# A change to a kernel

A Trainium2 kernel in Tile. Each change is traced through the code before it is run; then its result is given, and at the end why.

## The inputs

From the reference program:

~~~python
D_MODEL = 1024
BATCH = 1
SEQ = 256
DEPTH = 2
N_A = (DEPTH + 1) // 2
N_B = DEPTH // 2
HEAD_DIM = 64
A_GROUPS = 3
A_HEADS_PER_GROUP = 5
A_HEADS = A_GROUPS * A_HEADS_PER_GROUP
A_WIDTH = A_HEADS * HEAD_DIM
DILATED_PATTERNS = ((128, 1), (512, 4), (2048, 16))
QUERY_BLOCK = 128
ROT_DIM = HEAD_DIM // 4
ROPE_THETA = 500000.0
NEG_INF = -1e30
CHUNK = 128
GMLP_HALF = 2 * D_MODEL
GMLP_GROUPS = 8
N_EXPERT_GROUPS = 4
EXPERTS_PER_GROUP = 4
N_EXPERTS = N_EXPERT_GROUPS * EXPERTS_PER_GROUP
TOP_K_INNER = 2
D_EXPERT = 256
EPS = 1e-6
kernel_name = "hybrid_dilated_attn_gmlp_hmoe_encoder"
_drawn_inputs = setup_inputs
def setup_inputs(seed: int = 0) -> dict:
    key = jax.random.key(seed)
    ks = jax.random.split(key, 24)
    f32 = jnp.float32
    def nrm(k, shape, fan_in, s=1.0):
        return jax.random.normal(k, shape, f32) * (s * fan_in ** -0.5)
    def gain(k, shape):
        return 1.0 + 0.02 * jax.random.normal(k, shape, f32)
    D = D_MODEL
    return {
        "x": jax.random.normal(ks[0], (BATCH, SEQ, D), f32),
        "c": jax.random.normal(ks[1], (BATCH, D), f32),
        "norm_mix": gain(ks[2], (DEPTH, D)),
        "norm_ffn": gain(ks[3], (DEPTH, D)),
        "w_ada": nrm(ks[4], (DEPTH, D, 6 * D), D, 0.5),
        "b_ada": 0.01 * jax.random.normal(ks[5], (DEPTH, 6 * D), f32),
        "a_w_qkv": nrm(ks[6], (N_A, D, 3 * A_WIDTH), D),
        "a_w_o": nrm(ks[7], (N_A, A_WIDTH, D), A_WIDTH),
        "b_w_in": nrm(ks[8], (N_B, D, 2 * GMLP_HALF), D),
        "b_v_gain": gain(ks[9], (N_B, GMLP_HALF)),
        "b_w_s": nrm(ks[10], (N_B, GMLP_GROUPS, CHUNK, CHUNK), CHUNK),
        "b_b_s": 1.0 + 0.01 * jax.random.normal(ks[11], (N_B, GMLP_GROUPS, CHUNK), f32),
        "b_w_o": nrm(ks[12], (N_B, GMLP_HALF, D), GMLP_HALF),
        "r_w_group": nrm(ks[13], (DEPTH, D, N_EXPERT_GROUPS), D),
        "r_b_group": 0.01 * jax.random.normal(ks[14], (DEPTH, N_EXPERT_GROUPS), f32),
        "r_w_expert": nrm(ks[15], (DEPTH, N_EXPERT_GROUPS, D, EXPERTS_PER_GROUP), D),
        "r_b_expert": 0.01 * jax.random.normal(ks[16], (DEPTH, N_EXPERT_GROUPS, EXPERTS_PER_GROUP), f32),
        "e_w_gate": nrm(ks[17], (DEPTH, N_EXPERTS, D, D_EXPERT), D),
        "e_w_up": nrm(ks[18], (DEPTH, N_EXPERTS, D, D_EXPERT), D),
        "e_w_down": nrm(ks[19], (DEPTH, N_EXPERTS, D_EXPERT, D), D_EXPERT),
        "final_norm": gain(ks[20], (D,)),
    }
def setup_inputs(seed=0):
    import zlib
    import numpy as np
    out = dict(_drawn_inputs(seed))
    spreads = {}
    factors = {'norm_mix': 4.728,
     'norm_ffn': 3.771,
     'b_ada': 2.864,
     'b_v_gain': 8.0,
     'b_b_s': 8.0,
     'r_b_group': 5.013,
     'r_b_expert': 8.0,
     'final_norm': 2.951}
    for name, (base, spread) in spreads.items():
        noise = np.random.default_rng([zlib.crc32(name.encode()), seed]).standard_normal(out[name].shape)
        drawn = base * np.exp(spread * noise) if base else spread * noise
        out[name] = __import__('jax').numpy.asarray(drawn.astype(out[name].dtype))
    for name, factor in factors.items():
        out[name] = (out[name] * factor).astype(out[name].dtype)
    return out
~~~

## The kernel

This version passes the check below. Parts that the changes do not touch are left out, as marked.

~~~python
from contextlib import ExitStack
import concourse.bass as bass
import concourse.tile as tile
from concourse import mybir
from concourse._compat import with_exitstack
F32 = mybir.dt.float32
F32R = mybir.dt.float32r
BF16 = mybir.dt.bfloat16
I32 = mybir.dt.int32
U32 = mybir.dt.uint32
AF = mybir.ActivationFunctionType
OP = mybir.AluOpType
AX = mybir.AxisListType
PSUM = bass.MemoryType.PSUM
P = 128
D = 1024
T = 256
DC = D // P
NB = T // P
NH = 15
HD = 64
NE = 16
CAP = 32
SL = 2 * CAP
NEG = -1e30
EPS = 1e-6
W8, W4, K1 = 18, 8, 8
W2 = 8
F_Y = (4, 0, 0, 0)
RG = 0
I_LN = 1
W3 = 2
QA = 1
A_B = ((3, 0, 0, 0), (0, 0, 0, 0))
A_C = (1, 4, 6)
LB = 0
A_G = (1, 2, 1, 1, 1)
A_J = (1, 2, 3, 4, 5, 6, 7)
A_V, A_S, A_O = (3, 4, 6, 7), (0, 1, 1, 1, 1, 1, 1, 1, 1, 1, 1, 1, 1), (0, 0, 0, 1, 1, 1, 1, 1)
A_E = ((0, 0, 0, 0, 0, 0, 0, 0), (0, 0, 0, 0, 0, 0, 0, 0))
ON_PE = (tuple(range(12, 24)), tuple(range(0, 8)))
C_ID, C_IOTA, C_I16, C_G16, C_COS, C_SIN, C_FOLD, C_N = 0, 128, 160, 176, 192, 208, 224, 256
K_B, K_NORM, K_VG, K_C, K_S, K_N = 0, 96, 128, 144, 152, 160
@with_exitstack
def encoder(ctx: ExitStack, tc: tile.TileContext, a: dict, out: bass.AP, dbg=None):
    nc = tc.nc
    ctx.enter_context(tc.manual_schedule())
    const = ctx.enter_context(tc.tile_pool(name="const", bufs=1))
    w8 = ctx.enter_context(tc.tile_pool(name="w8", bufs=W8))
    w4 = ctx.enter_context(tc.tile_pool(name="w4", bufs=W4))
    k1 = ctx.enter_context(tc.tile_pool(name="k1", bufs=K1))
    sm = ctx.enter_context(tc.tile_pool(name="sm", bufs=3))
    ps = ctx.enter_context(tc.tile_pool(name="ps", bufs=1, space=PSUM))
    def big(name, shape=(P, 2048), dt=F32):
        return w8.tile(list(shape), dt, name=name, tag="w8")
    def mid(name, shape=(P, D), dt=F32):
        return w4.tile(list(shape), dt, name=name, tag="w4")
    def small(name, shape=(P, T), dt=F32):
        return k1.tile(list(shape), dt, name=name, tag="k1")
    def warm(n):
        p = bank("warm")
        for _ in range(n):
            mm(p, zeros.to_broadcast([P, P]), zeros.to_broadcast([P, 512]), start=True, stop=True)
    def load(name, src, shape=(P, 2048)):
        t = big(name, shape)
        nc.sync.dma_start(t, src)
        return t
    def bank(name, shape=(P, 512)):
        return ps.tile(list(shape), F32, name=name, tag="b", bufs=4)
    def bank2(name, shape=(P, 1024)):
        return ps.tile(list(shape), F32, name=name, tag="s", bufs=2)
    mm = nc.tensor.matmul
    V, S, G = nc.vector, nc.scalar, nc.gpsimd
    def rows(src, n):
        return bass.AP(tensor=src.tensor, offset=src.offset, ap=[[0, P], [1, n]])
    X = [const.tile([P, D], F32, name=f"X{b}") for b in range(NB)]
    cact = const.tile([P, D], F32, name="cact")
    cz = const.tile([P, DC, 37], F32, name="cz")
    G.memset(cz, 0.0)
    cst = const.tile([P, C_N], F32, name="cst")
    cols = const.tile([P, K_N], F32, name="cols")
    nc.sync.dma_start(cols, a["cols"])
    nc.sync.dma_start(cst, a["cst"][:, 0:C_N])
    trif = small("trif", (P, P))
    nc.sync.dma_start(trif, a["cst"][:, C_N:C_N + P])
    for b in range(NB):
        nc.sync.dma_start(X[b], a["x"][b * P:(b + 1) * P, :])
    rb = const.tile([P, 48], F32, name="rb")
    ident = cst[:, C_ID:C_ID + P]
    iota = cst[:, C_IOTA:C_IOTA + CAP]
    junk = const.tile([P, 512], BF16, name="junk")
    nhalf = const.tile([P, 1], F32, name="nhalf")
    G.memset(nhalf, -0.5)
    tri = const.tile([P, P], BF16, name="tri")
    G.tensor_copy(tri, trif)
    ones = const.tile([P, 1], BF16, name="ones")
    G.memset(ones, 1.0)
    zeros = const.tile([P, 1], BF16, name="zeros")
    G.memset(zeros, 0.0)
    sg = [const.tile([P, NB, 2, SL], F32, name=f"sg{i}") for i in range(2)]
    for t in sg:
        G.memset(t, 0.0)
    sx = const.tile([P, NB, 2, SL], F32R, name="sx")
    G.memset(sx.bitcast(F32), 0.0)
    modc = [const.tile([P, 48], F32, name=f"modc{l}") for l in range(2)]
    GS = {}
    FN, fin = [], []
    ada_next = [0]
    gt = {}
    def ada_cols(l, i):
        if i < 8:
            return (i, 8 + i)
        if i < 12:
            return (16 + 2 * (i - 8), 17 + 2 * (i - 8))
        if i < 20:
            return (24 + i - 12, 32 + i - 12)
        return (40 + 2 * (i - 20), 41 + 2 * (i - 20))
    def gains(l, f, j0, j1):
        if (l, f) not in GS:
            GS[l, f] = (const.tile([P, DC], F32, name=f"G{l}{f}"), const.tile([P, DC], F32, name=f"B{l}{f}"))
        g, b = GS[l, f]
        sh, sc = (24, 32) if f else (0, 8)
        kb = K_B + 48 * l
        kn = K_NORM + 16 * l + 8 * f
        for j in [slice(j0, j1)]:
            o = lambda base: slice(base + j0, base + j1)
            V.tensor_tensor(g[:, j], modc[l][:, o(sc)], cols[:, o(kb + sc)], op=OP.add)
            V.scalar_tensor_tensor(g[:, j], g[:, j], 1.0, cols[:, o(kn)], op0=OP.add, op1=OP.mult)
            V.tensor_tensor(b[:, j], modc[l][:, o(sh)], cols[:, o(kb + sh)], op=OP.add)
    def row_gate(l, f):
        ada_upto(24 * l + (24 if f else 12))
        c0 = 40 if f else 16
        col = sm.tile([P, DC], F32, name="gcol")
        V.tensor_tensor(col, modc[l][:, c0:c0 + 8], cols[:, K_B + 48 * l + c0:K_B + 48 * l + c0 + 8], op=OP.add)
        g = mid("gt")
        row_of(g, col)
        gt[l, f] = g
    def row_of(out, col):
        for h in range(2):
            p = bank("pgt", (P, 4, P))
            for j in range(4):
                nc.tensor.transpose(p[:, j, :], col[:, 4 * h + j:4 * h + j + 1].to_broadcast([P, P]), ident)
            S.activation(out[:, h * 512:(h + 1) * 512], p.rearrange("p a b -> p (a b)"), AF.Copy)
    ada_wait = []
    def ada_load(n):
        for _ in range(n):
            l, i = divmod(ada_next[0], 24)
            ada_next[0] += 1
            ada_wait.append((l, i, load("wada", a["w_ada"][l, i])))
    def ada(n, ahead=0):
        for _ in range(n):
            if not ada_wait:
                ada_load(1)
            l, i, w = ada_wait.pop(0)
            if i in ON_PE[l]:
                ada_mm(l, i, w)
            else:
                ada_tile(l, i, w)
                if i == 19:
                    gains(l, 1, 0, 8)
        if ahead > len(ada_wait):
            ada_load(ahead - len(ada_wait))
    acc, rows_done = {}, []
    def ada_mm(l, i, w):
        i0, i1 = ON_PE[l][0], ON_PE[l][-1]
        if i == i0:
            acc[l] = bank("pada")
        e = 5 - (i - i0) // 2
        for q in range(4):
            k = 4 * (i % 2) + q
            mm(acc[l][q * 32:(q + 1) * 32, :], cz[:, k, e:e + 32], w[:, q * 512:(q + 1) * 512], start=(i == i0),
               stop=(i == i1), skip_group_check=True)
        if i == i1:
            t = mid("arow", (P, 512))
            S.activation(t, acc[l], AF.Copy)
            rows_done.append((l, i0 // 2, (i1 + 1 - i0) // 2, t))
    def ada_close():
        while rows_done:
            l, r0, n, t = rows_done.pop(0)
            p = bank("pcol", (P, 4, n))
            for q in range(4):
                mm(p[:, q, :], t[:, q * P:(q + 1) * P], cst[:, C_FOLD:C_FOLD + n], start=True, stop=True)
            V.tensor_copy(modc[l][:, 4 * r0:4 * (r0 + n)].rearrange("p (r q) -> p q r", q=4), p)
            gains(l, 0 if r0 == 0 else 1, 0, 8)
    def ada_tile(l, i, w):
        for h, c in enumerate(ada_cols(l, i)):
            V.scalar_tensor_tensor(w[:, h * D:(h + 1) * D], w[:, h * D:(h + 1) * D], 1.0, cact, op0=OP.mult, op1=OP.mult,
                                   accum_out=modc[l][:, c:c + 1])
    def ada_upto(n):
        while ada_next[0] - len(ada_wait) < n:
            ada(1)
        ada_close()
    def square(src, n, ss):
        S.activation(junk, src[:, n * 512:(n + 1) * 512], AF.Square, scale=1.0 / 32.0,
                     accum_out=ss[:, n:n + 1])
    def rstd(ss):
        V.scalar_tensor_tensor(ss[:, 2:3], ss[:, 0:1], EPS, ss[:, 1:2], op0=OP.add, op1=OP.add)
        r = sm.tile([P, 1], F32, name="rstd")
        G.tensor_tensor(r, ss[:, 2:3], nhalf, op=OP.pow)
        return r
    def sums():
        return [sm.tile([P, 3], F32, name="ss") for b in range(NB)]
    def turn_x(xT, b, h, eng):
        p = bank("ptr", (P, 4, P))
        for j in range(4):
            nc.tensor.transpose(p[:, j, :], X[b][:, (4 * h + j) * P:(4 * h + j + 1) * P], ident)
        o = xT[:, 4 * h:4 * h + 4, b * P:(b + 1) * P]
        if eng is S:
            S.activation(o, p, AF.Copy)
        else:
            eng.tensor_copy(o, p)
    def turn_all(squares=True):
        xT = big("xT", (P, DC, T))
        for h in range(2):
            for b in range(NB):
                turn_x(xT, b, h, V if h == squares else S)
                if squares and h == 0:
                    square(X[b], 1, fin[b])
        return xT, [rstd(fin[b]) for b in range(NB)]
    def row_scale(rs):
        p = bank("prs", (P, T))
        for b in range(NB):
            nc.tensor.transpose(p[:, b * P:(b + 1) * P], rs[b].to_broadcast([P, P]), ident)
        r = small("rsr")
        V.tensor_copy(r, p)
        return r
    def natural(x):
        return x.rearrange("p (m r) -> p r m", r=2)
    def parity(x):
        return x.rearrange("p (r m) -> p r m", r=2)
    def modulate(l, j, xT, rsr, hx, w, n, done=None):
        g, bb = GS[l, 0]
        t = small("hj")
        if l:
            V.scalar_tensor_tensor(t, xT[:, j, :], g[:, j:j + 1], rsr, op0=OP.mult, op1=OP.mult)
        else:
            V.scalar_tensor_tensor(parity(t), natural(xT[:, j, :]), g[:, j:j + 1], natural(rsr), op0=OP.mult,
                                   op1=OP.mult)
        fresh = not done
        if fresh:
            done = mid("whi", dt=F32R), mid("wlo", dt=F32R)
            S.activation(done[0][:, :n], w, AF.Copy)
        S.activation(hx[0][:, j, :], t, AF.Identity, bias=bb[:, j:j + 1])
        V.scalar_tensor_tensor(hx[1][:, j, :], t, bb[:, j:j + 1], hx[0][:, j, :].bitcast(F32), op0=OP.add,
                               op1=OP.subtract)
        if fresh:
            V.tensor_tensor(done[1][:, :n], w, done[0][:, :n].bitcast(F32), op=OP.subtract)
        return [done]
    def split(w, n, m=P):
        hi, lo = mid("whi", dt=F32R), mid("wlo", dt=F32R)
        S.activation(hi[:m, :n], w, AF.Copy)
        V.tensor_tensor(lo[:m, :n], w, hi[:m, :n].bitcast(F32), op=OP.subtract)
        return hi, lo
    def residual(y, g, b, n):
        sl = slice(n * 512, (n + 1) * 512)
        t = mid("rt", (P, 512))
        V.tensor_tensor(t, y[:, sl], g[:, sl], op=OP.mult)
        V.tensor_tensor(X[b][:, sl], X[b][:, sl], t, op=OP.add)
        if (b, n) == (0, 0):
            fin[:] = sums()
        if n == 0:
            square(X[b], n, fin[b])
    RT = {}
    def router_load(l):
        RT[l] = small("wr", (P, DC, 32))
        nc.sync.dma_start(RT[l], a["w_r"][l])
    def router_prep(l):
        ada_upto(24 * l + 20)
        g, bb = GS[l, 1]
        wr = RT[l]
        wg = const.tile([P, DC, 32], F32, name="wg", tag="wg", bufs=1)
        V.tensor_tensor(wg, wr, g[:, :, None].to_broadcast([P, DC, 32]), op=OP.mult)
        p = bank("plb", (P, 24))
        for k in range(DC):
            mm(p, bb[:, k:k + 1].to_broadcast([P, P]), wr[:, k, 0:24], start=(k == 0), stop=(k == 7))
        lb = sm.tile([P, 24], F32, name="lb", bufs=1)
        V.tensor_tensor(lb, p, rb[:, 24 * l:24 * l + 24], op=OP.add)
        RT[l] = (wg, lb)
    def three(x, w):
        return ((x[0], w[0]), (x[1], w[0]), (x[0], w[1]))
    WTS = {}
    def weights(l, p, part):
        w = WTS.setdefault((l, p), {})
        if part not in w and p < 8:
            w[part] = True
            if part < 2:
                for e in range(2):
                    w[e, part] = load("wgu", a["e_gu"][l, 2 * p + e, part])
            else:
                for e in range(2):
                    w[2, e] = load("wdn", a["e_dn"][l, 2 * p + e], (P, 2, D))
    def attention():
        csil = sm.tile([P, DC], F32, name="csil", bufs=1)
# ... lines 294 to 312 left out
        def acc(b, n):
            return pq[b, n][:, :480] if n < 2 else pk[b][:, (n - 2) * 512:(n - 2) * 512 + 480]
        def project(o, j, w):
            for b in range(NB):
                for i, (x_, w_) in enumerate(three(hx, w)):
                    for n in range(2):
                        mm(o(b, n), x_[:, j, b * P:(b + 1) * P], w_[:, n * 480:(n + 1) * 480],
                           start=(j == 0 and i == 0), stop=(j == 7 and i == 2))
        for j in range(DC):
            if j:
                wa[j] = load("wada", a["w_ada"][0, j])
            w = load("wqk", a["w_qk"][j], (P, 1920))
            if j:
                ada_tile(0, j, wa[j])
            gains(0, 0, j, j + 1)
            ws = modulate(0, j, xT, rsr, hx, w[:, 0:960], 960)
            ws.append(split(w[:, 960:1920], 960))
            for u in range(2):
                project(lambda b, n: acc(b, 2 * u + n), j, ws[u])
        ada_next[0] = DC
        wv = {0: load("wv", a["w_v"][0], (P, 2, 960))}
        vs = {0: split(wv[0][:, 0, :], 960)}
        QK = [big("QK", (P, 30, HD)) for b in range(NB)]
# ... lines 336 to 344 left out
        VV = big("VV", (P, NB, 960))
        QT = [big("QT", (P, 8, T)) for _ in range(2)]
        def rope(b):
            r1, r2 = QK[b][:, :, 0:8], QK[b][:, :, 8:16]
            cos = cst[:, None, C_COS + 8 * b:C_COS + 8 * b + 8].to_broadcast([P, 30, 8])
            sin = cst[:, None, C_SIN + 8 * b:C_SIN + 8 * b + 8].to_broadcast([P, 30, 8])
            t = mid("rope", (P, 4, 30, 8))
            V.tensor_tensor(t[:, 0], r1, cos, op=OP.mult)
            V.tensor_tensor(t[:, 1], r2, sin, op=OP.mult)
            V.tensor_tensor(t[:, 2], r2, cos, op=OP.mult)
            V.tensor_tensor(t[:, 3], r1, sin, op=OP.mult)
            V.tensor_tensor(r1, t[:, 0], t[:, 1], op=OP.subtract)
            V.tensor_tensor(r2, t[:, 2], t[:, 3], op=OP.add)
        def turn_qk(b, u):
            p = bank2("pT", (P, 8, P))
            for c in range(8):
                w = P if c < 7 else HD
                src = QK[b].rearrange("p h d -> p (h d)")[:, u * 960 + c * P:u * 960 + c * P + w]
                nc.tensor.transpose(p[:w, c, :], src, ident)
            sl = slice(b * P, (b + 1) * P)
            S.activation(QT[u][:, 0:7, sl], p[:, 0:7, :], AF.Copy)
            V.tensor_copy(QT[u][:HD, 7, sl], p[:HD, 7, :])
        pav, PT, prob, tot = {}, {}, {}, {}
        mask = []
        def score(s):
            h, qb = divmod(s, 2)
            p = bank2("pS")
            own = slice(qb * P, (qb + 1) * P)
            for g, (c0, keys) in enumerate(((128, slice(0, T)), (512, own), (384, own))):
                i = 3 * h + g
                r = slice((i % 2) * HD, (i % 2) * HD + HD)
                mm(p[:, c0:c0 + keys.stop - keys.start], QT[0][r, i // 2, own], QT[1][r, i // 2, keys],
                   start=True, stop=True)
            return p
        def soften(s, p):
            e = mid("prob", (P, 512))
            mn = sm.tile([P, 1], F32, name="mn")
            V.tensor_tensor_reduce(e, p[:, 128:640], mask[0][:, s % 2, :], -0.125, -NEG, OP.add, OP.min, mn)
            tot[s] = sm.tile([P, 1], F32, name="tot")
            S.activation(e, e, AF.Exp, bias=mn, scale=-1.0, accum_out=tot[s])
            prob[s] = e
        def normalise(s):
            ri = sm.tile([P, 1], F32, name="ri")
            V.reciprocal(ri, tot.pop(s))
            V.tensor_scalar_mul(prob[s], prob[s], ri)
        def turn(s):
            h, qb = divmod(s, 2)
            if qb == 0:
                PT[h] = PT[h - 1] if h % 2 else big("PT", (P, 2, 4, T))
            e = prob.pop(s)
            p = bank("pP", (P, 4, P))
            for c in range(4):
                nc.tensor.transpose(p[:, c, :], e[:, c * P:(c + 1) * P], ident)
            S.activation(PT[h][:, h % 2, :, qb * P:(qb + 1) * P], p, AF.Copy)
        def values(h):
            for g in range(3):
                i = 3 * h + g
                c = i // 2
                if i % 2 == 0:
                    pav[c] = bank("pav", (P, T))
                r = slice((i % 2) * HD, (i % 2) * HD + HD)
                for kb in range(NB):
                    v = VV[:, kb, i * HD:(i + 1) * HD]
                    if g == 0:
                        mm(pav[c][r, :], v, PT[h][:, h % 2, kb, :], start=(kb == 0), stop=(kb == NB - 1),
                           skip_group_check=True)
                    else:
                        own = slice(kb * P, (kb + 1) * P)
                        mm(pav[c][r, own], v, PT[h][:, h % 2, 4 - g, own], start=(kb == 0), stop=True,
                           skip_group_check=True)
                if i % 2 == 1 or i == NH - 1:
                    w = P if i % 2 else HD
                    S.activation(natural(ox[0][:w, c, :]), parity(pav[c][:w, :]), AF.Copy)
                    V.tensor_tensor(natural(ox[1][:w, c, :]), parity(pav[c][:w, :]),
                                    natural(ox[0][:w, c, :].bitcast(F32)), op=OP.subtract)
        for j in range(DC):
            if j + 1 < DC:
                if (j + 1) % 2 == 0:
                    wv[j + 1] = load("wv", a["w_v"][(j + 1) // 2], (P, 2, 960))
                if j == 5:
                    mask.append(load("mask", a["mask"], (P, NB, 512)))
                vs[j + 1] = split(wv[(j + 1) // 2 * 2][:, (j + 1) % 2, :], 960)
            else:
                soften(0, score(0))
            project(lambda b, n: pv[b, n][:, :480], j, vs.pop(j))
            if j < 2:
                rope(j)
            elif 3 <= j < 7:
                turn_qk((j - 3) % 2, (j - 3) // 2)
            if j in A_V:
                ada(1)
            if j == 7:
                ada(0, 3)
        router_load(0)
        nc.sync.dma_start(rb, rows(a["rb"], 48))
        for b in range(NB):
            for n in range(2):
                o = VV[:, b, n * 480:(n + 1) * 480]
                if n:
                    V.tensor_copy(o, pv[b, n][:, :480])
                else:
                    S.activation(o, pv[b, n][:, :480], AF.Copy)
        ox = (big("ohi", (P, 8, T), F32R), big("olo", (P, 8, T), F32R))
        wo = {}
        def load_wo(i):
            if i < 3:
                wo[i] = load("wo", a["w_o"][2 * i * P:(2 * i + 2) * P, :].rearrange("(k p) d -> p k d", p=P), (P, 2, D))
            else:
                wo[i] = big("wo", (P, 2, D))
                nc.sync.dma_start(wo[i][:, 0, :], a["w_o"][6 * P:7 * P, :])
                nc.sync.dma_start(wo[i][:HD, 1, :], a["w_o"][7 * P:7 * P + HD, :])
        def split_wo(c):
            m = P if c < 7 else HD
            return split(wo[c // 2][:m, c % 2, :], D, m)
        y, ws = [], {}
        def project_out(c):
            m = P if c < 7 else HD
            for d in (c, c + 1, c + 2):
                if d < 8 and d not in ws:
                    if d % 2 == 0 and d // 2 not in wo:
                        load_wo(d // 2)
                    ws[d] = split_wo(d)
            if c < 6:
                for b in range(NB):
                    proj_out(y, b, ox, ws[c], c, m, c == 0, False)
        for s in range(1, 13):
            if s < 10:
                p = score(s)
            if A_S[s]:
                ada(1, 3)
            if 2 <= s < 12:
                turn(s - 2)
            if 1 <= s < 11:
                normalise(s - 1)
            if s < 10:
                soften(s, p)
            if s >= 4 and s % 2 == 0:
                values((s - 4) // 2)
            if s in (6, 8):
                load_wo(s // 2 - 3)
            if s == 8:
                ws[0] = split_wo(0)
            if s >= 10:
                if s == 10:
                    y += [bank2("y") for b in range(NB)]
                project_out(s - 10)
        for c in range(3, 8):
            project_out(c)
            ada(A_O[c], 3 if c < 7 else 0)
            if c == 3:
                ada_close()
            if c == 4:
                row_gate(0, 0)
                weights(0, 0, 0)
                weights(0, 0, 1)
            if c == 6:
                router_prep(0)
                weights(0, 0, 2)
            if c == 7:
                ada_load(3 - len(ada_wait))
                weights(0, 1, 0)
                weights(0, 1, 1)
                ada_load(LB)
        for n in range(2):
            for b in range(NB):
                for c in (6, 7):
                    proj_out(y, b, ox, ws[c], c, P if c < 7 else HD, False, c == 7, (n,))
                residual(y[b], gt[0, 0], b, n)
    def proj_out(y, b, x, w, c, m, first, last, ns=(0, 1)):
        for i, (x_, w_) in enumerate(three(x, w)):
            for n in ns:
                mm(y[b][:, n * 512:(n + 1) * 512], x_[:m, c, b * P:(b + 1) * P], w_[:m, n * 512:(n + 1) * 512],
                   start=(first and i == 0), stop=(last and i == 2))
    IN, INS = {}, {}
    def in_load(j):
        if j not in IN:
            IN[j] = load("win", a["w_in"][j])
    def in_split(j, u):
        if (j, u) not in INS:
            INS[j, u] = split(IN[j][:, u * D:(u + 1) * D], D)
        return INS[j, u]
    def gating():
        xT, rs = turn_all(False)
        rsr = row_scale(rs)
        warm(W2)
        hx = (big("hhi", (P, DC, T), F32R), big("hlo", (P, DC, T), F32R))
        pq = {(b, n): bank("pq") for b in range(NB) for n in range(2)}
        pk = [bank2("pk") for b in range(NB)]
        def acc(b, n):
            return pq[b, n] if n < 2 else pk[b][:, (n - 2) * 512:(n - 1) * 512]
        win, ws = {}, {}
        def fetch_load(t):
            if t < 8 and t not in win:
                win[t] = load("win", a["w_in"][8 + t])
        def fetch(i):
            if i < 16:
                t = i // 2
                fetch_load(t)
                ws[i] = split(win[t][:, (i % 2) * D:(i % 2 + 1) * D], D)
        wo, wos = {}, {}
        def fetch_o(c):
            if c < 16:
                if c % 2 == 0:
                    wo[c // 2] = load("bwo", a["b_wo"][c // 2], (P, 2, D))
                wos[c] = split(wo[c // 2][:, c % 2, :], D)
        for j in range(DC):
            if j + 1 < DC:
                in_load(j + 1)
            if j == 6:
                fetch_load(0)
            if j == 7:
                fetch_load(1)
            if j in A_J:
                ada(1)
            wj = modulate(1, j, xT, rsr, hx, IN[j][:, 0:D], D, INS.get((j, 0)))
            wj.append(in_split(j, 1))
            for u in range(2):
                for b in range(NB):
                    for i, (x_, w_) in enumerate(three(hx, wj[u])):
                        for n in range(2):
                            mm(acc(b, 2 * u + n), x_[:, j, b * P:(b + 1) * P], w_[:, n * 512:(n + 1) * 512],
                               start=(j == 0 and i == 0), stop=(j == 7 and i == 2))
        vv = [big("vv") for b in range(NB)]
        gx = ([big("ghi", (P, 8, T), F32R) for _ in range(2)], [big("glo", (P, 8, T), F32R) for _ in range(2)])
        st = [sm.tile([P, 4, 6], F32, name="bst") for b in range(NB)]
        fetch(0)
        fetch(1)
        for n in range(4):
            for b in range(NB):
                S.activation(vv[b][:, n * 512:(n + 1) * 512], acc(b, n), AF.Gelu)
                V.bn_stats(st[b][:, n, :], vv[b][:, n * 512:(n + 1) * 512])
        def layer_norm():
            mv = [sm.tile([P, 2], F32, name="bmv") for b in range(NB)]
            r = [sm.tile([P, 2], F32, name="lrs") for b in range(NB)]
            for b in range(NB):
                V.bn_aggr(mv[b], st[b].rearrange("p a b -> p (a b)"))
                V.tensor_scalar_add(r[b][:, 0:1], mv[b][:, 1:2], EPS)
                G.tensor_tensor(r[b][:, 1:2], r[b][:, 0:1], nhalf, op=OP.pow)
            for b in range(NB):
                V.tensor_scalar(vv[b], vv[b], mv[b][:, 0:1], r[b][:, 1:2], op0=OP.subtract, op1=OP.mult)
        ada(A_G[0])
        wb = big("wb", (P, 2, 8, P))
        wsb, bsb = wb[:, 0], wb[:, 1]
        nc.sync.dma_start(wsb, a["w_s"])
        row_of(bsb.rearrange("p a b -> p (a b)"), cols[:, K_S:K_S + 8])
        uT = {}
        held = []
        def gate_split():
            while held:
                c, tf = held.pop(0)
                hi = gx[0][c // 8][:, c % 8, :]
                S.activation(hi, tf, AF.Copy)
                V.tensor_tensor(gx[1][c // 8][:, c % 8, :], tf, hi.bitcast(F32), op=OP.subtract)
        def gate_chunk(c):
            gate_split()
            p = bank("pvs", (P, T))
            for b in range(NB):
                mm(p[:, b * P:(b + 1) * P], vv[b][:, c * P:(c + 1) * P], wsb[:, c // 2, :], start=True, stop=True)
            t = small("gch", (P, NB, P))
            V.scalar_tensor_tensor(t, p.rearrange("p (b q) -> p b q", b=NB), cols[:, K_VG + c:K_VG + c + 1],
                                   bsb[:, c // 2:c // 2 + 1, :].to_broadcast([P, NB, P]), op0=OP.mult, op1=OP.add)
            tf = t.rearrange("p b q -> p (b q)")
            V.tensor_tensor(tf, tf, uT[c // 4][:, c % 4, :], op=OP.mult)
            held.append((c, tf))
        for n in range(4):
            pu = [bank("pu", (P, 2, T)) for _ in range(2)]
            for q in range(4):
# ... lines 612 to 618 left out
                for k in range(2):
                    kc = 2 * q + k
                    for f in range(4):
                        for u, (x_, w_) in enumerate(three(hx, w)):
                            mm(pu[f // 2][:, f % 2, :], w_[:, k * 512 + f * P:k * 512 + (f + 1) * P], x_[:, kc, :],
                               start=(kc == 0 and u == 0 and f % 2 == 0), stop=(kc == 7 and u == 2),
                               skip_group_check=True)
                if n > 0:
                    gate_chunk(4 * (n - 1) + q)
                if A_G[1 + n] > q // 2 and q % 2 == QA:
                    ada(1)
            uT[n] = mid("uT", (P, 4, T))
            for u in range(2):
                S.activation(uT[n][:, 2 * u:2 * u + 2, :], pu[u], AF.Gelu)
        y = [bank2("y") for b in range(NB)]
        for c in range(16):
# ... lines 635 to 643 left out
            if c in A_C:
                ada(min(1, 48 + len(ada_wait) - ada_next[0]))
            if c == 9:
                row_gate(1, 0)
# ... lines 648 to 658 left out
    def experts(l):
# ... lines 660 to 678 left out
        L = sm.tile([P, NB, 24], F32, name="L", bufs=1)
        for b in range(NB):
            mm(pt[:, b, :], lt[:, b * P:(b + 1) * P], cst[:, C_FOLD:C_FOLD + 32], start=True, stop=True)
        ada(A_B[l][0])
        y = [bank2("y") for b in range(NB)]
        fills = [(b, n) for b in range(NB) for n in range(2)]
        def fill(k):
            for _ in range(k):
                b, n = fills.pop(0)
                sl = slice(n * 512, (n + 1) * 512)
                mm(y[b][:, sl], ident, X[b][:, sl], start=True, stop=False, skip_group_check=True)
        def gate_at(i):
            if l == 1 and RG == i:
                row_gate(l, 1)
        fill(F_Y[0])
# ... lines 694 to 696 left out
        m8 = sm.tile([P, 2, NB, 8], F32, name="m8", bufs=1)
        i8 = sm.tile([P, 2, NB, 8], U32, name="i8", bufs=1)
# ... lines 699 to 704 left out
        ls = sm.tile([P, NB, NE], F32, name="ls", bufs=1)
# ... lines 706 to 711 left out
        oh = sm.tile([P, 2, NB, NE], F32, name="oh", bufs=1)
        for k in range(2):
            V.tensor_tensor(oh[:, k], i16, i8[:, 1, :, k:k + 1].to_broadcast([P, NB, NE]), op=OP.is_equal)
        a16 = sm.tile([P, NB, NE], BF16, name="a16", bufs=1)
# ... lines 716 to 724 left out
        rk = sm.tile([P, NB, NE], F32, name="rk", bufs=1)
# ... lines 726 to 732 left out
        mb = sm.tile([P, NB, 8], F32, name="mb", bufs=1)
        V.tensor_reduce(mb, pc.rearrange("p b (q e) -> p b q e", e=2), axis=AX.X, op=OP.max)
        z = sm.tile([P, NB, 5], F32, name="z", bufs=1)
# ... lines 736 to 738 left out
        dn = sm.tile([P, 2, NB], F32, name="dn", bufs=1)
# ... lines 740 to 746 left out
        gf = sm.tile([P, NB, NE], F32, name="gate", bufs=1)
        V.tensor_tensor(gf, oh[:, 0], oh[:, 1], op=OP.add)
        def weigh(p):
            t = sg[p % 2]
            es = slice(2 * p, 2 * p + 2)
            for b in range(NB):
                G.tensor_tensor(t[:, b, :, b * CAP:(b + 1) * CAP], sel[:, b, es, :].bitcast(F32),
                                gf[:, b, es, None].to_broadcast([P, 2, CAP]), op=OP.mult)
            return t
        mc = sm.tile([P, 2, 8], F32, name="mc", bufs=1)
        V.tensor_tensor(mc[:, 0, :], mb[:, 0, :], mb[:, 1, :], op=OP.max)
        nx = sm.tile([P, 8], I32, name="nx", bufs=1)
# ... lines 759 to 762 left out
        def gather(o, d0, d1):
            pg = {}
            for xi, x_ in enumerate((xhi, xlo)):
                for d in range(d0, d1):
                    if d % 4 == 0 and xi == 0:
                        xeT[o, d // 4] = big("xeT", (P, 4, 8, SL))
                    if xi == 0:
                        pg[d] = bank("pg", (P, 8, SL))
                    for b in range(NB):
                        mm(pg[d][:, :, b * CAP:(b + 1) * CAP], x_[:, b, d * P:(d + 1) * P],
                           sel[:, b, 8 * o:8 * o + 8, :], start=(b == 0 and xi == 0), stop=(xi == 1),
                           skip_group_check=True)
            for d in range(d0, d1):
                t = xeT[o, d // 4][:, d % 4]
                if d % (2 if o or l else 4):
                    S.activation(t, pg[d], AF.Identity, bias=bb[:, d:d + 1], scale=g[:, d:d + 1])
                else:
                    V.tensor_scalar(t, pg[d], g[:, d:d + 1], bb[:, d:d + 1], op0=OP.mult, op1=OP.add)
        def gate_up(p, o, x):
            n = 512 // len(o)
            for i, t in enumerate(o):
                for k in range(DC):
                    for e in range(2):
                        c = (k % 4) * 512 + i * n
                        mm(t[e * SL:(e + 1) * SL, 0:n], x(k, e), WTS[l, p][e, k // 4][:, c:c + n],
                           start=(k == 0), stop=(k == 7), skip_group_check=True)
        def slots(src, t=None):
            t = bank("pst", (P, T)) if t is None else t[:, 0:T]
            for b in range(NB):
                nc.tensor.transpose(t[:, b * P:(b + 1) * P], src[:, b].rearrange("p e c -> p (e c)"), ident)
            gs_ = sm.tile([P, 1], F32, name="gs", bufs=4)
            S.activation(junk[:, :T], t, AF.Copy, accum_out=gs_)
            st = small("ST", dt=F32R)
            V.tensor_scalar(st, t, 0.0, None, op0=OP.is_gt)
            return gs_, st
        def activate(gate, up, gs_):
            s = small("silu")
            S.activation(s, gate, AF.Silu)
            V.scalar_tensor_tensor(s, up, gs_, s, op0=OP.mult, op1=OP.mult)
            return s
        def turn(s, t=None):
            t = bank("pat", (P, 2, P)) if t is None else t[:, 0:T].rearrange("p (f q) -> p f q", f=2)
            for f in range(2):
                nc.tensor.transpose(t[:, f, :], s[:, f * P:(f + 1) * P], ident)
            o = small("atT", (P, 2, P))
            V.tensor_copy(o, t)
            return o
        def down(p, at, ts=(None, None), Y=None, last=False):
            hi, lo, w = Y or (mid("yhi", dt=F32R), mid("ylo", dt=F32R), mid("yw"))
            for n in range(2):
                t = bank("pd") if ts[n] is None else ts[n]
                for f in range(2):
                    for e in range(2):
                        mm(t[e * SL:(e + 1) * SL, :], at[:, f, e * SL:(e + 1) * SL],
                           WTS[l, p][2, e][:, f, n * 512:(n + 1) * 512], start=(f == 0), stop=(f == 1),
                           skip_group_check=True)
                sl = slice(n * 512, (n + 1) * 512)
                V.tensor_tensor(w[:, sl], t, gt[l, 1][:, sl], op=OP.mult)
                if not last or n == 0:
                    S.activation(hi[:, sl], w[:, sl], AF.Copy)
                if not last:
                    V.tensor_tensor(lo[:, sl], w[:, sl], hi[:, sl].bitcast(F32), op=OP.subtract)
            if last:
                sl = slice(0, 512)
                V.tensor_tensor(lo[:, sl], w[:, sl], hi[:, sl].bitcast(F32), op=OP.subtract)
            return hi, lo, w
        def scatter(st, Y, first, last, bs=(0, 1), ns=(0, 1)):
            for b in bs:
                for xi in range(2):
                    for n in ns:
                        mm(y[b][:, n * 512:(n + 1) * 512], st[:, b * P:(b + 1) * P],
                           Y[xi][:, n * 512:(n + 1) * 512], start=(first and xi == 0),
                           stop=(last and xi == 1), skip_group_check=True)
        def extra(p):
            v = nc.values_load(nx[0:1, p:p + 1], min_val=0, max_val=3)
            with tc.If(v > 0):
                rx = sm.tile([P, NB, 2], F32, name="rx", bufs=1)
                V.tensor_copy(rx, rk[:, :, 2 * p:2 * p + 2])
                with tc.For_i(0, v, 1):
                    V.tensor_scalar_add(rx, rx, -float(CAP))
                    gx = small("gx", (P, NB, 2, SL))
                    for b in range(NB):
                        V.tensor_tensor(sx[:, b, :, b * CAP:(b + 1) * CAP], iota[:, None, :].to_broadcast([P, 2, CAP]),
                                        rx[:, b, :, None].to_broadcast([P, 2, CAP]), op=OP.is_equal)
                    for b in range(NB):
                        V.tensor_tensor(gx[:, b], sx[:, b].bitcast(F32),
                                        gf[:, b, 2 * p:2 * p + 2, None].to_broadcast([P, 2, SL]), op=OP.mult)
                    sxf = sx.rearrange("p b e c -> p b (e c)")
                    xr = mid("xr")
                    tx = [bank("px") for _ in range(3)]
                    for n in range(2):
                        t = tx[n]
                        for b in range(NB):
                            for xi, x_ in enumerate((xhi, xlo)):
                                mm(t, sxf[:, b, :], x_[:, b, n * 512:(n + 1) * 512], start=(b == 0 and xi == 0),
                                   stop=(b == 1 and xi == 1))
                        if n:
                            V.tensor_copy(xr[:, n * 512:(n + 1) * 512], t)
                        else:
                            S.activation(xr[:, n * 512:(n + 1) * 512], t, AF.Copy)
                    Y = mid("yhi", dt=F32R), mid("ylo", dt=F32R), mid("yw")
                    xe = Y[2].rearrange("p (d s) -> p d s", d=DC)
                    for h in range(2):
                        t = tx[2 - 2 * h].rearrange("p (a b) -> p a b", a=4)
                        for j in range(4):
                            nc.tensor.transpose(t[:, j, :], xr[:, (4 * h + j) * P:(4 * h + j + 1) * P], ident)
                        for j in range(4):
                            d = 4 * h + j
                            if h:
                                V.tensor_scalar(xe[:, d, :], t[:, j, :], g[:, d:d + 1], bb[:, d:d + 1],
                                                op0=OP.mult, op1=OP.add)
                            else:
                                S.activation(xe[:, d, :], t[:, j, :], AF.Identity, bias=bb[:, d:d + 1],
                                             scale=g[:, d:d + 1])
                    gs_, st = slots(gx, tx[1])
                    gate_up(p, (tx[2], tx[0]), lambda k, e: xe[:, k, e * SL:(e + 1) * SL])
                    Y = down(p, turn(activate(tx[2][:, 0:T], tx[0][:, 0:T], gs_), tx[1]), (tx[0], tx[2]), Y)
                    for n in range(2):
                        scatter(st, Y, False, False, ns=(n,))
        weights(l, 0, 0)
        weights(l, 0, 1)
        weights(l, 0, 2)
        weights(l, 1, 0)
        weights(l, 1, 1)
        gather(0, 0, 4)
        fill(F_Y[2])
        gate_at(2)
        ada(A_B[l][1])
        gather(0, 4, 6)
        fill(F_Y[3])
        gate_at(3)
        ada(A_B[l][2])
        gather(0, 6, 8)
        fill(len(fills))
        nxt = slots(weigh(0))
        sgn = weigh(1)
        ada(A_B[l][3])
        prev = None
        for p in range(8):
            gs_, st = nxt
            pgu[p] = bank("pgu")
            gate_up(p, [pgu[p]], lambda k, e: xeT[p // 4, k // 4][:, k % 4, 2 * (p % 4) + e, :])
            weights(l, p + 1, 2)
            if p > 3:
                weights(l, p + 2, 0)
            if l == 1 and p == 7:
                FN.append(load("fn", rows(a["fn"], D), (P, D)))
            if p == 0 and l == 0:
                ada_close()
                row_gate(l, 1)
            extra(p)
            weights(l, p + 2, 0)
            weights(l, p + 2, 1)
            act = activate(pgu[p][:, 0:T], pgu[p][:, T:2 * T], gs_)
            if p + 1 < 8:
                nxt = slots(sgn)
                if p + 2 < 8:
                    sgn = weigh(p + 2)
            if p < 4:
                gather(1, 2 * p, 2 * p + 2)
            ada(A_E[l][p])
            if prev:
                scatter(*prev, False, False, (0,))
            at = turn(act)
            if prev:
                scatter(*prev, False, False, (1,))
            prev = (st, down(p, at, last=p == 7))
        if l == 0:
            in_load(0)
            ada_load(1)
            in_split(0, 0)
        st, Y = prev
        for b in range(NB):
            s = st[:, b * P:(b + 1) * P]
            mm(y[b][:, 0:512], s, Y[0][:, 0:512], start=False, stop=False, skip_group_check=True)
            mm(y[b][:, 512:D], s.bitcast(F32), Y[2][:, 512:D], start=False, stop=True,
               skip_group_check=True)
            mm(y[b][:, 0:512], s, Y[1][:, 0:512], start=False, stop=True, skip_group_check=True)
        (store if l else refresh)(y)
    def refresh(y):
        fin[:] = sums()
        for b in range(NB):
            for n in range(2):
                sl = slice(n * 512, (n + 1) * 512)
                V.tensor_copy(X[b][:, sl], y[b][:, sl])
                square(X[b], n, fin[b])
    def store(y):
        ss = sums()
        z = big("z", (P, NB, D))
        junk2 = mid("junk", dt=BF16)
        for b in range(NB):
            S.activation(junk2, y[b], AF.Square, scale=1.0 / 32.0, accum_out=ss[b][:, 0:1])
        r = [sm.tile([P, 1], F32, name="rstd") for b in range(NB)]
        for b in range(NB):
            V.tensor_scalar_add(ss[b][:, 1:2], ss[b][:, 0:1], EPS)
            G.tensor_tensor(r[b], ss[b][:, 1:2], nhalf, op=OP.pow)
            V.tensor_tensor(z[:, b, :], y[b], FN[0], op=OP.mult)
        for b in range(NB):
            for n in range(2):
                sl = slice(n * 512, (n + 1) * 512)
                o = mid("o", (P, 512))
                if b:
                    V.tensor_scalar_mul(o, z[:, b, sl], r[b])
                else:
                    S.activation(o, z[:, b, sl], AF.Copy, scale=r[b])
                (nc.scalar if n else nc.sync).dma_start(out[b * P:(b + 1) * P, sl], o)
    attention()
    if dbg: dbg("X_attn", X)
    experts(0)
    if dbg: dbg("X_moe0", X)
    gating()
    if dbg: dbg("X_gate", X)
    experts(1)
def _layout(np, i):
    f = lambda n: np.asarray(i[n])
    ada = f("w_ada").transpose(0, 2, 1).reshape(2, 6, DC, P, D)
    tiles = []
    for s in (0, 3):
        tiles.append(np.stack([ada[:, s], ada[:, s + 1]], axis=3))
        tiles.append(ada[:, s + 2].reshape(2, 4, 2, P, D).transpose(0, 1, 3, 2, 4))
    w_ada = np.concatenate(tiles, axis=1).reshape(2, 24, P, 2 * D)
    w_row = f("w_ada").reshape(2, 2, 4, P, 12, 512).transpose(0, 4, 1, 3, 2, 5).reshape(2, 24, P, 2 * D)
    for l in range(2):
        w_ada[l, ON_PE[l]] = w_row[l, ON_PE[l]]
    perm = [g * 5 + h for h in range(5) for g in range(3)]
    qkv = f("a_w_qkv")[0].reshape(D, 3, NH, HD)[:, :, perm, :].reshape(DC, P, 3, NH * HD)
    w_qk = qkv[:, :, 0:2].reshape(DC, P, 2 * NH * HD)
    w_v = qkv[:, :, 2].reshape(4, 2, P, NH * HD).transpose(0, 2, 1, 3)
    w_o = f("a_w_o")[0].reshape(NH, HD, D)[perm].reshape(NH * HD, D)
    w_in = f("b_w_in")[0]
    w_u = w_in[:, :2 * D].reshape(2, 4, P, 4, 512).transpose(3, 0, 2, 1, 4).reshape(8, P, 2 * D)
    w_in = np.concatenate([w_in[:, 2 * D:].reshape(8, P, 2 * D), w_u], axis=0)
    w_s = f("b_w_s")[0].transpose(2, 0, 1)
    b_wo = f("b_w_o")[0].reshape(8, 2, P, D).transpose(0, 2, 1, 3)
    gu = np.stack([f("e_w_gate"), f("e_w_up")], axis=3).reshape(2, NE, 2, 4, P, 512)
    e_gu = gu.transpose(0, 1, 2, 4, 3, 5).reshape(2, NE, 2, P, 2048)
    e_dn = f("e_w_down").reshape(2, NE, 2, P, D).transpose(0, 1, 3, 2, 4).reshape(2, NE, P, 2048)
    w_r = np.zeros((2, P, DC, 32), np.float32)
    w_r[..., 0:4] = f("r_w_group").reshape(2, DC, P, 4).transpose(0, 2, 1, 3)
    w_r[..., 8:24] = f("r_w_expert").transpose(0, 2, 1, 3).reshape(2, DC, P, 16).transpose(0, 2, 1, 3)
    rb = np.concatenate([f("r_b_group"), np.full((2, 4), NEG, np.float32), f("r_b_expert").reshape(2, 16)],
                        axis=1).reshape(1, 48)
    col = lambda v, n: v.reshape(n, P).T
    cols = np.concatenate([col(f("b_ada").reshape(-1), 96)]
                          + [col(f(n)[l], DC) for l in range(2) for n in ("norm_mix", "norm_ffn")]
                          + [col(f("b_v_gain")[0], 16), col(f("c")[0], DC),
                             col(f("b_b_s").reshape(-1), 8)], axis=1)
    cst = np.zeros((P, C_N + P), np.float32)
    cst[:, C_ID:C_ID + P] = np.eye(P)
    k = np.arange(P)
    cst[:, C_N:C_N + P] = k[:, None] <= k[None, :]
# ... lines 1014 to 1030 left out
def kernel(**inputs):
    import numpy as np
    import concourse.bacc as bacc
    from concourse.bass_utils import run_bass_kernel_spmd
    arrays = _layout(np, inputs)
    nc = bacc.Bacc("TRN2", target_bir_lowering=False, num_devices=1)
    a = {n: nc.dram_tensor(n, v.shape, F32, kind="ExternalInput").ap() for n, v in arrays.items()}
    out = nc.dram_tensor("out", (T, D), F32, kind="ExternalOutput").ap()
    with tile.TileContext(nc) as tc:
        encoder(tc, a, out)
    r = run_bass_kernel_spmd(nc, [arrays], core_ids=[0])
    return r.results[0]["out"].reshape(1, T, D)
~~~

## The check

Each version is built for the chip and then run in the instruction-level simulator with its race detector on. The run must end, and the outputs must be finite and agree with the reference within bounds. A version can fail by a data race, a semaphore race, a deadlock, NaN or inf, wrong values, a read of memory that it has not written, or a refusal by the build. The simulator fills memory that was never written with NaN and refuses most reads of bytes that still belong to an earlier tile. Tile gives a tile its slot at its first write; tiles of one tag take their slots in the order in which the code first writes them, while other ready work may be reordered; a deadlock over slots is found when the kernel is built.

## Change 1, to the kernel above

~~~diff
--- before.py
+++ after.py
@@ -31,14 +31,14 @@
 I_LN = 1
 W3 = 2
 QA = 1
-A_B = ((3, 0, 0, 0), (0, 0, 0, 0))
+A_B = ((0, 0, 0, 0), (0, 0, 0, 0))
 A_C = (1, 4, 6)
 LB = 0
 A_G = (1, 2, 1, 1, 1)
 A_J = (1, 2, 3, 4, 5, 6, 7)
-A_V, A_S, A_O = (3, 4, 6, 7), (0, 1, 1, 1, 1, 1, 1, 1, 1, 1, 1, 1, 1), (0, 0, 0, 1, 1, 1, 1, 1)
-A_E = ((0, 0, 0, 0, 0, 0, 0, 0), (0, 0, 0, 0, 0, 0, 0, 0))
-ON_PE = (tuple(range(12, 24)), tuple(range(0, 8)))
+A_V, A_S, A_O = (3, 4, 6, 7), (0, 1, 1, 1, 1, 1, 1, 1, 1, 0, 0, 0, 0), (0, 0, 0, 1, 0, 1, 1, 1)
+A_E = ((1, 1, 1, 1, 1, 1, 1, 1), (0, 0, 0, 0, 0, 0, 0, 0))
+ON_PE = (tuple(range(12, 20)), ())
 C_ID, C_IOTA, C_I16, C_G16, C_COS, C_SIN, C_FOLD, C_N = 0, 128, 160, 176, 192, 208, 224, 256
 K_B, K_NORM, K_VG, K_C, K_S, K_N = 0, 96, 128, 144, 152, 160
 @with_exitstack
@@ -156,8 +156,9 @@
                 ada_mm(l, i, w)
             else:
                 ada_tile(l, i, w)
-                if i == 19:
-                    gains(l, 1, 0, 8)
+                if i == 19 or (l, i) == (1, 7):
+                    gains(l, int(i == 19), 0, 8)
+        ahead = min(ahead, 24 - ada_next[0] + len(ada_wait))
         if ahead > len(ada_wait):
             ada_load(ahead - len(ada_wait))
     acc, rows_done = {}, []
@@ -484,6 +485,8 @@
                 load_wo(s // 2 - 3)
             if s == 8:
                 ws[0] = split_wo(0)
+            if s == 9:
+                ada_close()
             if s >= 10:
                 if s == 10:
                     y += [bank2("y") for b in range(NB)]
@@ -491,8 +494,6 @@
         for c in range(3, 8):
             project_out(c)
             ada(A_O[c], 3 if c < 7 else 0)
-            if c == 3:
-                ada_close()
             if c == 4:
                 row_gate(0, 0)
                 weights(0, 0, 0)
@@ -501,7 +502,7 @@
                 router_prep(0)
                 weights(0, 0, 2)
             if c == 7:
-                ada_load(3 - len(ada_wait))
+                ada_load(1)
                 weights(0, 1, 0)
                 weights(0, 1, 1)
                 ada_load(LB)
@@ -899,6 +900,9 @@
         ada(A_B[l][3])
         prev = None
         for p in range(8):
+            ada(A_E[l][p])
+            if p < 7 and A_E[l][p]:
+                ada_load(1)
             gs_, st = nxt
             pgu[p] = bank("pgu")
             gate_up(p, [pgu[p]], lambda k, e: xeT[p // 4, k // 4][:, k % 4, 2 * (p % 4) + e, :])
@@ -920,7 +924,6 @@
                     sgn = weigh(p + 2)
             if p < 4:
                 gather(1, 2 * p, 2 * p + 2)
-            ada(A_E[l][p])
             if prev:
                 scatter(*prev, False, False, (0,))
             at = turn(act)
~~~

### Trace

1. Diff, hunk by hunk.
   - Constants: `A_B[0][0]` goes 3→0. `A_S` loses s=9..12 and `A_O` loses c=4. `A_E[0]` becomes eight ones. `ON_PE` becomes (12..19, ()). These move uses of the `wada` tiles (tag w8), `acc` (a tag b bank) and `arow` (w4).
   - `ada`: a gains call is added for (1,7), and `ahead` gets a cap.
   - s loop: `ada_close()` is placed at s=9 and removed from c==3 (`pcol` bank, `modc[0]`, GS[0,1]).
   - c==7: `ada_load(1)` replaces `ada_load(3 - len(ada_wait))`.
   - Expert loop: `ada(A_E[l][p])` moves to the top of each p, followed by one `ada_load(1)` for p<7 where `A_E` is set.

2. Tile sequence in attention.
   - After the j loop `ada_next` is 8. `A_V` consumes 8..11, then `ada(0,3)` loads 12, 13, 14 (next 15; cap is min(3, 24-12+0)=3).
   - s=1: pop 12, load 15. s=8: pop 19, with next=22 and two waiting; the cap is 4, so 22 is loaded (next 23, waiting 20, 21, 22).
   - s=9..12 consume nothing.
   - c=3: pop 20; the cap is 24-23+2=3, so 23 is loaded.
   - c=4: `ada(0,3)`, cap 3, no load. c=5: pop 21, cap 2, no load. c=6: pop 22. c=7: pop 23, nothing waiting, then `ada_load(1)` brings (1,0).
   - All 24 tiles of layer 0 are consumed.

3. Is the PE accumulation of 12..19 right?
   - `e = 5 - (i - i0) // 2` gives 5, 5, 4, 4, 3, 3, 2, 2. The start flag is set only at i=12, once for each 32-partition quadrant. The Trainium skill's page on PSUM says `first_mm` clears a bank per quadrant written, so the four quadrants do not clear each other.
   - At i=19, `rows_done` gets (0, 6, 4, t). `ada_close` writes `modc[0][:, 24:40]`, then runs `gains(0, 1, 0, 8)`, which reads columns 24..39. These are exactly the columns written.
   - The fold table's fill is left out, but four of its columns were already used for layer 1's n=4.

4. Do columns 40..47 of layer 0 have a writer?
   - Tiles 20..23 take `ada_tile`, with columns (40,41)..(46,47). In `_layout`, `w_ada[l, ON_PE[l]]` now replaces only 12..19, so tiles 20..23 keep the transposed form that `ada_tile` needs.
   - `row_gate(0, 1)` at p=0 calls `ada_upto(24)`. There next is 26 with one waiting, so 25 are done. That read is covered.

5. The empty tuple: `w_ada[1, ()] = w_row[1, ()]`. NumPy casts an empty non-array sequence used as an index to an integer one, so both sides have zero rows. Nothing is copied and nothing is raised.

6. Is `gains(1,0)` complete before gating?
   - p=0..7 pop (1,0)..(1,7). At p=7, `(l, i) == (1, 7)` gives `int(False)` = 0, so `gains(1, 0, 0, 8)` runs.
   - It reads modc[1] columns 0..15, written as (i, 8+i). All are written by then, on the same V stream with tracked dependences. `GS[1, 0]` exists before `modulate(1, ...)`.
   - The final `ada_load(1)` brings (1,8). That makes 32 consumed, as in the earlier version, so gating's count is unchanged.

7. Banks of tag b: `pada` is now held from s=1 to s=8 instead of to s=12. `pcol` at s=9 is one short-lived bank, released by `V.tensor_copy`. PSUM pressure falls.

8. The w8 slots in experts(0): previously no `wada` tile lived through the p loop; now one always does. Does it fit in 18?
   - Lines 660 to 678, which make `xhi` and `xlo`, are left out. Their use `x_[:, b, d * P:(d + 1) * P]` is [P,NB,D], which at F32R is 8 KiB each.
   - The pools w8+w4+k1 take 144+32+8=184 KiB. The printed const tiles take about 21 KiB: X 8, cact 4, sg 2, and cz, cst, junk, sx, wg about 1 each, plus small ones. Out of about 208 KiB, 16 KiB more does not fit, so these two almost surely hold w8 slots.

9. Count by hand with x=2.
   - p=0 start: xeT[0,0..1] 2, x 2, expert pair 0: 6, pair 1: 4, `wada` (1,1) 1 = 15. `weights(1,2)` makes 17. After extra(0), pair 0 frees 4 and pair 2 takes 4, still 17. gather(1,0,2) writes xeT[1,0], giving 18. down(0) frees 2, giving 16.
   - p=1: (1,1) is swapped for (1,2), 16. `weights(2,2)` makes 18. After extra, 4 out and 4 in, 18. down(1) leaves 16.
   - p=2: (1,3) is loaded, 16. `weights(3,2)` makes 18. After extra, 18. Then `gather(1, 4, 6)` creates xeT[1,1], the nineteenth: xeT 4, x 2, pair 2's down tiles 2, pair 3: 6, pair 4: 4, wada 1. The earlier version reaches exactly 18 here.

10. Can something release a slot for that write?
    - Pair 2's `[2, e]` tiles are last read by `down(p, at, ...)`, after the gather in the code. `wada` (1,3) is last read by `ada(1)` at p=3. `xhi` and `xlo` are read by later extras, and pairs 3 and 4 are for later p.
    - xeT[1,1]'s first write is `V.tensor_scalar(t, pg[d], ...)` for d=4. `V.tensor_copy(o, t)` in `turn(act)`, which feeds down(2), follows it on V. In code order V waits for a slot that only later V work can release. If ready work may pass it, down(2) could run first, so this point alone leaves an escape.

11. A later point, p=4.
    - xeT[1,*] 2, x 2, pair 4: 6, pair 5: 4, `wada` (1,5) 1 = 15. `weights(5,2)` makes 17.
    - `if p > 3: weights(l, p + 2, 0)` needs two more: 19. The earlier version got exactly 18.
    - The second load stands before `extra(4)`, whose `gate_up` and `down` inside `tc.If` read pair 4. The slots it needs are released only after that block. `tc.manual_schedule()` keeps code order, and an If is a discrete unit, so moving the load past it is unlikely. The wait closes on itself.

12. Weighing. The values, columns, gains and PE flags trace clean. The fault is slot demand of 19 against `W8` = 18, first at xeT[1,1] in p=2 and again before the If at p=4. The build would find it before any simulated run. The uncertainty is the left-out allocation of `xhi`/`xlo` and how far work may be reordered. The forecast is a deadlock over w8 slots.

Verdict before the run: it deadlocks (chance of passing: 24 in 100).

### Result

The version deadlocked.

~~~text
DeadlockException: Deadlock detected!
Tile xeT_2118 (needed by I-2130, InstActivation from kernel.py::779) is waiting for a slot of tag 'w8' of pool 'w8' (bufs=18); all of that tag's slots are held by wada_1940, wdn_1735, wdn_1737, wdn_1959, wdn_1961, wgu_1874, wgu_1876, wgu_1878, wgu_1880, wgu_2098, wgu_2100, wgu_2102, wgu_2104, xeT_1421, xeT_1446, xeT_1677, xhi_1343, xlo_1344.
If the tiles on a line above must be live at the same time, raise bufs= for their tag or give some of them another tag.
  line 1042, in kernel: with tile.TileContext(nc) as tc:
~~~

## Trying a fix

Step 9 found it: xeT_2118 is xeT[1,1] at p=2, the nineteenth w8 tile. The message's eighteen holders match that list, with wada_1940 the prefetched (1,3). Dropping the prefetch from p=2 onward frees one slot there, and also before the If from p=4 (step 11).

~~~diff
--- before.py
+++ after.py
@@ -902,5 +902,5 @@
         for p in range(8):
             ada(A_E[l][p])
-            if p < 7 and A_E[l][p]:
+            if p < 2 and A_E[l][p]:
                 ada_load(1)
             gs_, st = nxt
~~~

Prefetches remain at p=0 and p=1, whose peaks are 18. From p=2 `ada(1)` loads when nothing waits and releases its tile before the weight loads, so p=2 peaks at 18, p=3 and p=4 at 18. All of (1,0) to (1,7) are still consumed and (1,8) still follows the loop. Remaining risks are left-out lines and the layer 1 columns now summed on V, which the build had not let run. Chance of passing: 84 in 100.

The patched version passed the check.

The run confirms that with no prefetch from p=2 onward the slots suffice and the values agree in the simulator; the patched version was not run on a chip. The patch cures the fault. It gives up loading (1,3) to (1,7) one trip early, and keeps the vector sums, the moved `ada` and the prefetches at p=0 and p=1. No run tested separately whether the prefetches from p=4 onward alone would have deadlocked. The peak of 18 given for p=3 before the run is one too high: `ada(1)` makes 17, and `gate_up` reads xeT[0,0] and xeT[0,1] for the last time before `weights(l, p + 1, 2)`, so that load makes only 16. By the same count a prefetch at p=3 or at p=6 would reach 17 and fit, while one at p=4 or p=5 would make 19, so the patch drops more prefetches than the count asks for. No run tested this either.

## Why change 1 failed

The rule is one slot for each live tile of a tag, and it comes from the code and the message's bufs=18. A tile that a later trip reads holds its slot through every first write in between that this read cannot run ahead of. Before the change no wada tile was alive in the expert loop, which stood at exactly 18 at this gather.

On a chip. The build stops while the instructions are being ordered, so no program exists and nothing reaches a chip.

The trace in hindsight. The forecast was right. Steps 8 and 9 decided it; step 8 placed xhi and xlo in w8 from left-out lines and a space total, and the message confirms both. Its words that a `wada` tile now always lives through the p loop are too wide: in the trip p=7 nothing is prefetched, and (1,7) is done with at the top of that trip. Step 10 left open that ready work might run `down` first; the result shows that it did not rescue the build. Step 10 names the `V.tensor_scalar` for d=4 as first write, while the message names an InstActivation, likely d=5; why that one is reported is not settled. Step 11's second shortage, 19 at p=4, was not reached, and its view of the If stays untested: the patched version has no waiting wada tile there either.

To carry over. When a change keeps a tile alive across first writes of other tiles of its tag, count the live tiles at each of those writes against bufs. Where every slot is held, check that some holder's last use can finish without waiting for that write.
